# A change to a kernel

A Trainium2 kernel in Tile. Each change is traced through the code before it is run; then its result is given, and at the end why.

## The inputs

From the reference program:

~~~python
D_MODEL = 2048
BATCH = 1
SEQ = 256
DEPTH = 1
N_BRANCH = 4
BRANCH_W = D_MODEL // 4
FOX_HEADS = 8
FOX_HD = BRANCH_W // FOX_HEADS
Q_BLOCK = 128
CONV_W = BRANCH_W
CONV_K = 31
GLA_HEADS = 4
GLA_DK = BRANCH_W // 2
GLA_DV = BRANCH_W
GLA_HK = GLA_DK // GLA_HEADS
GLA_HV = GLA_DV // GLA_HEADS
GLA_RANK = 16
GLA_TEMP = 16.0
GLA_CHUNK = 16
POOL_GROUPS = 4
POOL_GW = BRANCH_W // POOL_GROUPS
POOL_WINDOWS = (2, 4, 8, 16)
D_FF = 5632
FFN_K = 3
EPS = 1e-6
IN_SIZES = (BRANCH_W, BRANCH_W, BRANCH_W, FOX_HEADS,
            2 * CONV_W,
            GLA_DK, GLA_DK, GLA_DV, GLA_RANK, GLA_DV,
            BRANCH_W,
            N_BRANCH * D_MODEL)
D_IN = sum(IN_SIZES)
kernel_name = "hybrid_fox_conformer_gla_pool_block"
_first_inputs = setup_inputs
_narrow_inputs = setup_inputs
~~~

The reference program's inputs, by name, type and shape:

~~~text
x: float32 [1, 256, 2048]
norm1_g: float32 [1, 2048]
w_in: float32 [1, 2048, 12824]
fox_fb: float32 [1, 8]
fox_qg: float32 [1, 64]
fox_kg: float32 [1, 64]
conv_dw: float32 [1, 31, 512]
conv_db: float32 [1, 512]
conv_ln_g: float32 [1, 512]
conv_ln_b: float32 [1, 512]
gla_wa: float32 [1, 16, 256]
gla_ba: float32 [1, 256]
gla_og: float32 [1, 512]
pool_w: float32 [1, 4, 128, 128]
pool_scale: float32 [1, 512]
gate_b: float32 [1, 8192]
w_branch: float32 [1, 4, 512, 2048]
w_out: float32 [1, 2048, 2048]
norm2_g: float32 [1, 2048]
ffn_up: float32 [1, 2048, 11264]
ffn_dw: float32 [1, 3, 11264]
ffn_db: float32 [1, 11264]
ffn_down: float32 [1, 5632, 2048]
~~~

## The kernel

This version passes the check below.

~~~python
from contextlib import ExitStack
import numpy as np
import concourse.bass as bass
import concourse.tile as tile
from concourse import mybir
from concourse._compat import with_exitstack
F32 = mybir.dt.float32
F32R = mybir.dt.float32r
U8 = mybir.dt.uint8
AF = mybir.ActivationFunctionType
ALU = mybir.AluOpType
AX = mybir.AxisListType
PSUM = bass.MemoryType.PSUM
P = 128
S = 256
NT = 2
D = 2048
KT = D // P
BW = 512
NB = 4
DFF = 5632
NPAIR = DFF // BW
FH, FD = 8, 64
GH = 4
CK = 31
EPS = 1e-6
C_FOX, W_FOX = 0, 1544
C_CZ = 1544
C_GQ, C_GK = 2568, 2824
C_GV, W_GLA = 3080, 1040
C_PZ = 4120
C_GT = 4632
LEVELS = (64, 32, 16, 8, 4, 2, 1)
NEG = -1e30
LOAD = 4 * BW
WR = 3
DOWN = (3, 3, 2, 3)
WINDOWS = (2, 4, 8, 16)
K_ID = 0
K_T = 128
K_TLO = K_T + 7 * 128
K_TUP = K_TLO + 128
K_M = K_TUP + 128
K_CB = K_M + 7 * 128
K_RC = K_CB + 256
K_SEL = K_RC + 64
K_MS = K_SEL + 1024
K_ALL = K_MS + 2
def shape_constants():
    c = np.zeros((P, K_ALL), np.float32)
    u = np.arange(P)[:, None]
    t = np.arange(P)[None, :]
    c[:, K_ID : K_ID + P] = u == t
    for i, h in enumerate(LEVELS):
        same = u // h == t // h
        up = (t // h) % 2 == 1
        c[:, K_T + i * P : K_T + (i + 1) * P] = same & np.where(up, u <= t, u > t)
        c[:, K_M + i * P : K_M + (i + 1) * P] = (u // (2 * h) == t // (2 * h)) & ((u // h) % 2 == 0) & up
    c[:, K_TLO : K_TLO + P] = u > t
    c[:, K_TUP : K_TUP + P] = u <= t
    c[:, K_CB + P : K_CB + 2 * P] = np.where(t <= u, 0.0, NEG)
    for g, w in enumerate(WINDOWS):
        c[:, K_RC + 16 * g : K_RC + 16 * (g + 1)] = 1.0 / np.minimum(np.arange(16) + 1, w)
    for h in range(FH):
        for r in (h, FH + h):
            r += 64 * (h % 2)
            c[r, K_SEL + h * P : K_SEL + (h + 1) * P] = 1.0
    for b in (0, 64):
        c[b : b + 8, K_MS + 1] = 1.0
        c[b + 8 : b + 16, K_MS] = 1.0
        c[b + 8 : b + 16, K_MS + 1] = -1.0
    return c
@with_exitstack
def layer(ctx, tc, a):
    nc = tc.nc
    V, A, T = nc.vector, nc.scalar, nc.tensor
    w_in = a["w_in"][0]
    w_out = a["w_out"][0]
    w_branch = a["w_branch"][0]
    ffn_up = a["ffn_up"][0]
    ffn_down = a["ffn_down"][0]
    cst = ctx.enter_context(tc.tile_pool(name="cst", bufs=1))
    wp = ctx.enter_context(tc.tile_pool(name="wp", bufs=3))
    ap_ = ctx.enter_context(tc.tile_pool(name="act", bufs=4))
    accp = ctx.enter_context(tc.tile_pool(name="accp", bufs=4, space=PSUM))
    tpp = ctx.enter_context(tc.tile_pool(name="tpp", bufs=2, space=PSUM))
    mxp = ctx.enter_context(tc.tile_pool(name="mxp", bufs=2, space=PSUM))
    ident = cst.tile([P, P], F32, name="ident")
    A.dma_start(out=ident, in_=a["consts"][:, K_ID : K_ID + P])
    ones = cst.tile([P, P], F32, name="ones")
    V.memset(ones, 1.0)
    vecT = cst.tile([P, 5, P], F32, name="vecT")
    bg = []
    credit = [0.0]
    def pump(ns):
        credit[0] += ns
        while bg and credit[0] > 0:
            try:
                credit[0] -= next(bg[0])
            except StopIteration:
                bg.pop(0)
        if not bg:
            credit[0] = 0.0
    later = []
    def step(ns):
        if later:
            later.pop(0)()
        else:
            pump(ns)
    def flush():
        while later:
            later.pop(0)()
    def drain():
        while bg:
            for _ in bg[0]:
                pass
            bg.pop(0)
        credit[0] = 0.0
    def wtile(name, dt, ks, n, size, bufs=None):
        w = wp.tile([P, size], dt, name=name, bufs=bufs)
        return w[:, : ks * n].rearrange("p (j n) -> p j n", j=ks)
    def units(src, c0, n, nk, ks, ahead):
        for k0 in range(0, nk, ks):
            if k0 % ahead == 0:
                m = min(ahead, nk - k0)
                raw = wtile("wr", F32, m, n, LOAD, WR)
                nc.sync.dma_start(
                    out=raw,
                    in_=src[k0 * P : (k0 + m) * P, c0 : c0 + n].rearrange("(j p) n -> p j n", p=P),
                )
            part = raw[:, k0 % ahead : k0 % ahead + ks]
            hi = wtile("wh", F32R, ks, n, 2 * BW)
            A.copy(out=hi, in_=part)
            lo = wtile("wl", F32R, ks, n, 2 * BW)
            V.tensor_tensor(out=lo, in0=part, in1=hi.bitcast(F32), op=ALU.subtract)
            yield k0, hi, lo
    def prod_tok(src, c0, n, stat, budget=1200.0, tail=False):
        nk = len(stat)
        acc = [accp.tile([P, 512], F32, name="acc") for _ in range(NT)]
        for k0, hi, lo in units(src, c0, n, nk, 2, LOAD // 512):
            for ts in ((0,), (1,)) if tail and k0 + 2 == nk else ((0, 1),):
                for j in range(2):
                    xh, xl = stat[k0 + j]
                    for t in ts:
                        s = slice(t * P, (t + 1) * P)
                        o = acc[t][:, :n]
                        T.matmul(o, xh[:, s], hi[:, j], start=(k0 + j == 0), stop=False)
                        T.matmul(o, xl[:, s], hi[:, j], start=False, stop=False)
                for j in range(2):
                    xh, _ = stat[k0 + j]
                    for t in ts:
                        s = slice(t * P, (t + 1) * P)
                        T.matmul(
                            acc[t][:, :n], xh[:, s], lo[:, j], start=False, stop=(k0 + j == nk - 1)
                        )
            step(budget)
        return acc
    def prod_feat(src, c0, stat, budget=1200.0, ahead=None):
        nk = len(stat)
        acc = [accp.tile([P, 512], F32, name="acc") for _ in range(2)]
        for k0, hi, lo in units(src, c0, 256, nk, 4, ahead or LOAD // 256):
            for j in range(4):
                xh, xl = stat[k0 + j]
                for f in range(2):
                    fs = slice(f * P, (f + 1) * P)
                    o = acc[f][:, :S]
                    T.matmul(o, hi[:, j, fs], xh, start=(k0 + j == 0), stop=False)
                    T.matmul(o, hi[:, j, fs], xl, start=False, stop=False)
            for j in range(4):
                xh, _ = stat[k0 + j]
                for f in range(2):
                    fs = slice(f * P, (f + 1) * P)
                    T.matmul(acc[f][:, :S], lo[:, j, fs], xh, start=False, stop=(k0 + j == nk - 1))
            step(budget)
        return [x[:, :S] for x in acc]
    def rsqrt(pool, ssq, n, scale, tag):
        v = pool.tile([P, n], F32, name=tag + "v", tag=tag + "v")
        V.tensor_scalar(v, ssq, scale, EPS, ALU.mult, ALU.add)
        r = pool.tile([P, n], F32, name=tag + "r", tag=tag + "r")
        A.activation(r, v, AF.Sqrt)
        V.reciprocal(out=r, in_=r)
        e = pool.tile([P, n], F32, name=tag + "e", tag=tag + "e")
        V.tensor_tensor(out=e, in0=v, in1=r, op=ALU.mult)
        V.tensor_tensor(out=e, in0=e, in1=r, op=ALU.mult)
        V.tensor_scalar(e, e, -0.5, 1.5, ALU.mult, ALU.add)
        V.tensor_tensor(out=r, in0=r, in1=e, op=ALU.mult)
        return r
    def split_out(hi, lo, src, scale=None):
        if scale is None:
            A.copy(out=hi, in_=src)
            V.tensor_tensor(out=lo, in0=src, in1=hi.bitcast(F32), op=ALU.subtract)
        else:
            A.activation(hi, src, AF.Identity, scale=scale)
            V.scalar_tensor_tensor(
                out=lo, in0=src, scalar=scale, in1=hi.bitcast(F32), op0=ALU.mult, op1=ALU.subtract
            )
    def act_tiles():
        return (
            ap_.tile([P, 4, S], F32R, name="ah", tag="ah"),
            ap_.tile([P, 4, S], F32R, name="al", tag="al"),
        )
    def transposed(get, scales=None, tiles=None):
        hi, lo = tiles or act_tiles()
        for b in range(2):
            pt = tpp.tile([P, 2, S], F32, name="pt")
            for i in range(2):
                for t in range(NT):
                    T.transpose(pt[:, i, t * P : (t + 1) * P], get(t, 2 * b + i), ident)
            if scales is None:
                split_out(hi[:, 2 * b : 2 * b + 2], lo[:, 2 * b : 2 * b + 2], pt)
            else:
                for i in range(2):
                    split_out(hi[:, 2 * b + i], lo[:, 2 * b + i], pt[:, i], scales[2 * b + i])
        return hi, lo
    def stationary(pairs):
        return [(hi[:, j], lo[:, j]) for hi, lo in pairs for j in range(4)]
    VEC = {}
    with ExitStack() as ph1:
        p1 = ph1.enter_context(tc.tile_pool(name="p1", bufs=1))
        gp = ph1.enter_context(tc.tile_pool(name="gp", bufs=5))
        op_ = ph1.enter_context(tc.tile_pool(name="op", bufs=2))
        rstd = cst.tile([P, NT], F32, name="rstd")
        rbc = cst.tile([P, S], F32, name="rbc")
        y = p1.tile([P, NT, D], F32, name="y")
        xin = a["x"][0].rearrange("(t p) d -> p t d", p=P)
        n1row = p1.tile([16, P], F32, name="n1row")
        A.dma_start(out=n1row, in_=a["norm1_g"][0].rearrange("(r c) -> r c", c=P))
        n1g = p1.tile([P, 16], F32, name="n1g")
        ssq = p1.tile([P, NT, 4], F32, name="ssq")
        hT = [act_tiles() for _ in range(4)]
        hS = stationary(hT)
        def make_h(q):
            qs = slice(q * BW, (q + 1) * BW)
            nc.sync.dma_start(out=y[:, :, qs], in_=xin[:, :, qs])
            if q == 0:
                pv = mxp.tile([P, 512], F32, name="mx")
                T.transpose(pv[:, :16], n1row, ident[:16, :16])
                V.tensor_copy(out=n1g, in_=pv[:, :16])
            transposed(
                lambda t, i: y[:, t, (4 * q + i) * P : (4 * q + i + 1) * P],
                [n1g[:, 4 * q + i : 4 * q + i + 1] for i in range(4)],
                hT[q],
            )
            for t in range(NT):
                sq = gp.tile([P, NT, BW], F32, name="gt")
                A.activation(sq[:, 0], y[:, t, qs], AF.Square, accum_out=ssq[:, t, q : q + 1])
        def make_rstd():
            s1 = p1.tile([P, NT], F32, name="ssq1")
            V.tensor_reduce(out=s1, in_=ssq, axis=AX.X, op=ALU.add)
            V.tensor_copy(out=rstd, in_=rsqrt(p1, s1, NT, 1.0 / D, "x"))
            for t in range(NT):
                rb = p1.tile([P, P], F32, name="rb")
                V.tensor_scalar(rb, ones, rstd[:, t : t + 1], None, ALU.mult)
                pb = mxp.tile([P, 512], F32, name="mx")
                T.matmul(pb[:, :P], rb, ident, start=True, stop=True)
                V.tensor_copy(out=rbc[:, t * P : (t + 1) * P], in_=pb[:, :P])
        def load_vectors(pool):
            vrow = pool.tile([P, 5, P], F32, name="vrow")
            def rows(name, src, tl, r0, r1):
                A.dma_start(out=vrow[r0:r1, tl, :], in_=src)
                VEC[name] = (tl, r0)
            rows("n2", a["norm2_g"][0].rearrange("(r c) -> r c", c=P), 0, 0, 16)
            rows("ps", a["pool_scale"][0].rearrange("(r c) -> r c", c=P), 0, 16, 20)
            rows("og", a["gla_og"][0].rearrange("(r c) -> r c", c=P), 0, 20, 24)
            rows("lg", a["conv_ln_g"][0].rearrange("(r c) -> r c", c=P), 0, 24, 28)
            rows("lb", a["conv_ln_b"][0].rearrange("(r c) -> r c", c=P), 0, 28, 32)
            rows("cb", a["conv_db"][0].rearrange("(r c) -> r c", c=P), 0, 32, 36)
            for r0, nm in ((36, "fox_qg"), (37, "fox_kg")):
                for i in range(2):
                    A.dma_start(out=vrow[r0 : r0 + 1, 0, i * FD : (i + 1) * FD], in_=a[nm])
            VEC["qg"], VEC["kg"] = (0, 36), (0, 37)
            rows("cw", a["conv_dw"][0].rearrange("k (r c) -> (k r) c", c=P), 1, 0, 124)
            fdw = a["ffn_dw"][0].rearrange("k (r c) -> (k r) c", c=P)
            A.dma_start(out=vrow[:, 2, :], in_=fdw[0:128])
            A.dma_start(out=vrow[:, 3, :], in_=fdw[128:256])
            A.dma_start(out=vrow[0:8, 4, :], in_=fdw[256:264])
            VEC["fw"] = (2, 0)
            rows("fb", a["ffn_db"][0].rearrange("(r c) -> r c", c=P), 4, 8, 96)
            for tl, n in ((0, 38), (1, 124), (2, 128), (3, 128), (4, 96)):
                pv = mxp.tile([P, 512], F32, name="mx")
                T.transpose(pv[:, :n], vrow[:n, tl, :], ident[:n, :n])
                V.tensor_copy(out=vecT[:, tl, :n], in_=pv[:, :n])
        def vec(name, i=0):
            tl, r0 = VEC[name]
            q = tl * P + r0 + i
            return vecT[:, q // P, q % P : q % P + 1]
        def o_tiles():
            return (
                op_.tile([P, 4, S], F32R, name="oh", tag="oh"),
                op_.tile([P, 4, S], F32R, name="ol", tag="ol"),
            )
        def z_tok(dst, c0, w, n):
            for b0 in range(0, w, n):
                m = min(n, w - b0)
                acc = prod_tok(w_in, c0 + b0, m, hS)
                for t in range(NT):
                    A.activation(
                        dst[:, t, b0 : b0 + m], acc[t][:, :m], AF.Identity, scale=rstd[:, t : t + 1]
                    )
        def z_feat(dst, c0, scale=None, ahead=None):
            acc = prod_feat(w_in, c0, hS, ahead=ahead)
            for f in range(2):
                if scale is None:
                    V.tensor_tensor(out=dst[f], in0=acc[f], in1=rbc, op=ALU.mult)
                else:
                    V.scalar_tensor_tensor(
                        out=dst[f], in0=acc[f], scalar=scale, in1=rbc, op0=ALU.mult, op1=ALU.mult
                    )
        def gates(n):
            out = []
            for d in range(4):
                bias = gp.tile([P, BW], F32, name="gb", tag="gb", bufs=3)
                col = n * D + d * BW
                nc.sync.dma_start(
                    out=bias, in_=a["gate_b"][0:1, col : col + BW].partition_broadcast(P)
                )
                acc = prod_tok(w_in, C_GT + col, BW, hS)
                g = gp.tile([P, NT, BW], F32, name="gt")
                for t in range(NT):
                    V.scalar_tensor_tensor(
                        out=g[:, t], in0=acc[t], scalar=rstd[:, t : t + 1], in1=bias,
                        op0=ALU.mult, op1=ALU.add,
                    )
                A.activation(g, g, AF.Sigmoid)
                out.append(g)
            return out
        def branch(n, g, oT, first=False, done=None):
            st = stationary([oT])
            for d in range(4):
                acc = prod_tok(w_branch[n], d * BW, BW, st)
                for t in range(NT):
                    yd = y[:, t, d * BW : (d + 1) * BW]
                    if first:
                        V.tensor_tensor(out=yd, in0=acc[t], in1=g[d][:, t], op=ALU.mult)
                    else:
                        V.tensor_tensor(out=g[d][:, t], in0=acc[t], in1=g[d][:, t], op=ALU.mult)
                        V.tensor_tensor(out=yd, in0=yd, in1=g[d][:, t], op=ALU.add)
                if done is not None:
                    done(d)
        def bcast(ap, dim, n):
            ap = ap.unsqueeze(dim)
            shape = list(ap.shape)
            shape[dim] = n
            return ap.to_broadcast(shape)
        def pool_branch(pp, pw, sA, oT):
            s0, s1 = sA
            sm = pp.tile([P, 4, S], F32, name="pmix")
            for g in range(4):
                src, dst = (s0, s1)
                for i in range(g + 1):
                    sh = 1 << i
                    V.tensor_tensor(
                        out=dst[:, 16:], in0=src[:, g, 16:] if i == 0 else src[:, 16:],
                        in1=src[:, g, 16 - sh : 16 + S - sh] if i == 0 else src[:, 16 - sh : 16 + S - sh],
                        op=ALU.add,
                    )
                    src, dst = dst, (s1 if dst is not s1 else pool_tmp)
                    yield 340
                V.tensor_tensor(
                    out=sm[:, g, 0:16], in0=src[:, 16:32], in1=rc[:, 16 * g : 16 * g + 16], op=ALU.mult
                )
                V.tensor_tensor(
                    out=sm[:, g, 0:16], in0=sm[:, g, 0:16], in1=s0[:, g, 16:32], op=ALU.subtract
                )
                V.scalar_tensor_tensor(
                    out=sm[:, g, 16:], in0=src[:, 32:], scalar=1.0 / WINDOWS[g], in1=s0[:, g, 32:],
                    op0=ALU.mult, op1=ALU.subtract,
                )
                yield 600
            for g in range(4):
                pm = mxp.tile([P, 512], F32, name="mx")
                T.matmul(pm[:, :S], pw[:, g], sm[:, g], start=True, stop=True)
                split_out(oT[0][:, g], oT[1][:, g], pm[:, :S], vec("ps", g))
                yield 340
        def conv_branch(pp, up, gt, oT):
            A.activation(gt, gt, AF.Sigmoid)
            V.tensor_tensor(out=up[:, :, CK - 1 :], in0=up[:, :, CK - 1 :], in1=gt, op=ALU.mult)
            yield 1100
            acc = pp.tile([P, 4, S], F32, name="cacc")
            for j in range(CK):
                for c in range(4):
                    if j == 0:
                        V.tensor_scalar(
                            acc[:, c], up[:, c, 0:S], vec("cw", c), vec("cb", c), ALU.mult, ALU.add
                        )
                    else:
                        V.scalar_tensor_tensor(
                            out=acc[:, c], in0=up[:, c, j : j + S], scalar=vec("cw", 4 * j + c),
                            in1=acc[:, c], op0=ALU.mult, op1=ALU.add,
                        )
                    yield 340
            nrm = pp.tile([P, NT, BW], F32, name="cnrm")
            for t in range(NT):
                pt = mxp.tile([P, 512], F32, name="mx")
                for c in range(4):
                    T.transpose(pt[:, c * P : (c + 1) * P], acc[:, c, t * P : (t + 1) * P], ident)
                st = pp.tile([P, 6], F32, name="cst6", bufs=2)
                V.bn_stats(out=st, in_=pt)
                mv = pp.tile([P, 2], F32, name="cmv", bufs=2)
                V.bn_aggr(out=mv, in_=st)
                r = rsqrt(pp, mv[:, 1:2], 1, 1.0, f"cv{t}")
                V.tensor_scalar(nrm[:, t], pt, mv[:, 0:1], r, ALU.subtract, ALU.mult)
                yield 2000
            for b in range(2):
                pt = mxp.tile([P, 512], F32, name="mx")
                ov = pp.tile([P, 2, S], F32, name="cov", bufs=2)
                for i in range(2):
                    c = 2 * b + i
                    for t in range(NT):
                        T.transpose(
                            pt[:, i * S + t * P : i * S + (t + 1) * P],
                            nrm[:, t, c * P : (c + 1) * P], ident,
                        )
                    A.activation(
                        ov[:, i], pt[:, i * S : (i + 1) * S], AF.Silu, bias=vec("lb", c), scale=vec("lg", c)
                    )
                split_out(oT[0][:, 2 * b : 2 * b + 2], oT[1][:, 2 * b : 2 * b + 2], ov)
                yield 700
        def logsig(pp, src, n, tag):
            e = pp.tile([P, n], F32, name=tag + "e")
            A.activation(e, src, AF.Abs)
            A.activation(e, e, AF.Exp, scale=-1.0)
            A.activation(e, e, AF.Ln, bias=1.0)
            return e
        def gla_branch(pp, zc, gqT, gkT, tms, msk, wab, oT):
            aug = pp.tile([32, S], F32, name="aug")
            V.memset(aug, 1.0)
            pa = mxp.tile([P, 512], F32, name="mx")
            for t in range(NT):
                T.transpose(pa[:16, t * P : (t + 1) * P], zc[:, t, 512:528], ident)
            V.tensor_copy(out=aug[0:16], in_=pa[:16, :S])
            lh = pp.tile([P, NT, 256], F32R, name="lh")
            ll = pp.tile([P, NT, 256], F32R, name="ll")
            pl = mxp.tile([P, 512], F32, name="mx")
            for t in range(NT):
                T.matmul(
                    pl[:, t * 256 : (t + 1) * 256], aug[0:17, t * P : (t + 1) * P], wab[0:17],
                    start=True, stop=True,
                )
            e = logsig(pp, pl, 512, "gl")
            la = pp.tile([P, 512], F32, name="la")
            V.tensor_scalar(la, pl, 0.0, 1.0 / 16.0, ALU.min, ALU.mult)
            V.scalar_tensor_tensor(
                out=la, in0=e, scalar=-1.0 / 16.0, in1=la, op0=ALU.mult, op1=ALU.add
            )
            split_out(lh.rearrange("p t d -> p (t d)"), ll.rearrange("p t d -> p (t d)"), la)
            yield 2500
            sr = pp.tile([P, NT, BW], F32, name="sr")
            A.activation(sr, zc[:, :, 528:1040], AF.Sigmoid)
            V.tensor_tensor(out=sr, in0=sr, in1=zc[:, :, 528:1040], op=ALU.mult)
            yield 1100
            go = pp.tile([P, NT, BW], F32, name="go")
            gss = pp.tile([P, NT * GH], F32, name="gss")
            X = pp.tile([P, 2, NT, 8, P], F32, name="gx")
            for dt in range(2):
                ds = slice(dt * P, (dt + 1) * P)
                for t in range(NT):
                    for b in range(2):
                        px = mxp.tile([P, 512], F32, name="mx")
                        if b == 0:
                            parts = ((px, tms[:, 0:512]),)
                        else:
                            parts = (
                                (px[:, 0:384], tms[:, 512:896]),
                                (px[:, 384:512], tms[:, 896 + t * P : 896 + (t + 1) * P]),
                            )
                        for o, m in parts:
                            T.matmul(o, lh[:, t, ds], m, start=True, stop=False)
                            T.matmul(o, ll[:, t, ds], m, start=False, stop=True)
                        A.activation(
                            X[:, dt, t, 4 * b : 4 * b + 4].rearrange("p l s -> p (l s)"), px, AF.Exp
                        )
                yield 300
            for li, h in enumerate(LEVELS):
                xv = X[:, :, :, li].rearrange("p d t (b u h) -> p (d t) b u h", u=2, h=h)
                for u_, src in ((1, gqT), (0, gkT)):
                    sv = src.rearrange("p d (t b u h) -> p (d t) b u h", t=NT, u=2, h=h)
                    V.tensor_tensor(
                        out=xv[:, :, :, u_], in0=xv[:, :, :, u_], in1=sv[:, :, :, u_], op=ALU.mult
                    )
                yield 700
            for t, src in ((0, gkT), (1, gqT)):
                V.tensor_tensor(
                    out=X[:, :, t, 7], in0=X[:, :, t, 7], in1=src[:, :, t * P : (t + 1) * P], op=ALU.mult
                )
            yield 700
            at = pp.tile([P, 2, 4, P], F32, name="at")
            ao = pp.tile([P, 2, 2, P], F32, name="ao")
            for li in (7, 0, 1, 2, 3, 4, 5, 6):
                for h in range(2):
                    hs = slice(h * 64, (h + 1) * 64)
                    ps = mxp.tile([P, 512], F32, name="mx")
                    for dt in range(2):
                        for t in range(NT):
                            q = 2 * dt + t
                            if li == 7:
                                l_, r_ = (x[hs, dt, t * P : (t + 1) * P] for x in (gkT, gqT))
                            else:
                                l_ = r_ = X[hs, dt, t, li]
                            T.matmul(ps[:, q * P : (q + 1) * P], l_, r_, start=True, stop=True)
                    pv_ = ps.rearrange("p (q s) -> p q s", q=4)
                    if li == 7:
                        V.tensor_tensor(out=at[:, h], in0=pv_, in1=bcast(ident, 1, 4), op=ALU.mult)
                    else:
                        V.copy_predicated(at[:, h], bcast(msk[:, li * P : (li + 1) * P], 1, 4), pv_)
                    yield 620
            for h in range(2):
                hs = slice(h * 64, (h + 1) * 64)
                ps = mxp.tile([P, 512], F32, name="mx")
                for dt in range(2):
                    T.matmul(
                        ps[:, dt * P : (dt + 1) * P], X[hs, dt, 0, 7], X[hs, dt, 1, 7], start=True, stop=True
                    )
                A.copy(out=ao[:, h], in_=ps[:, :256].rearrange("p (d s) -> p d s", d=2))
            for dt in range(2):
                po = mxp.tile([P, 512], F32, name="mx")
                for t in range(NT):
                    for h in range(2):
                        c = (2 * dt + h) * P
                        o = po[:, (2 * t + h) * P : (2 * t + h + 1) * P]
                        if t == 1:
                            T.matmul(o, ao[:, h, dt], zc[:, 0, c : c + P], start=True, stop=False)
                        T.matmul(o, at[:, h, 2 * dt + t], zc[:, t, c : c + P], start=(t == 0), stop=True)
                for t in range(NT):
                    for h in range(2):
                        q = GH * t + 2 * dt + h
                        A.activation(
                            go[:, t, (2 * dt + h) * P : (2 * dt + h + 1) * P],
                            po[:, (2 * t + h) * P : (2 * t + h + 1) * P],
                            AF.Square, accum_out=gss[:, q : q + 1],
                        )
                A.copy(
                    out=go[:, :, dt * 256 : (dt + 1) * 256], in_=po.rearrange("p (t c) -> p t c", t=NT)
                )
                yield 100
            r = rsqrt(pp, gss, NT * GH, 1.0 / P, "gr")
            for t in range(NT):
                gv = go[:, t].rearrange("p (h d) -> p h d", h=GH)
                V.tensor_tensor(
                    out=gv, in0=gv, in1=bcast(r[:, t * GH : (t + 1) * GH], 2, P), op=ALU.mult
                )
            V.tensor_tensor(out=go, in0=go, in1=sr, op=ALU.mult)
            yield 3000
            yield from o_transposed(go, oT, [vec("og", c) for c in range(4)])
        def o_transposed(src, oT, scales=None):
            for b in range(2):
                pt = mxp.tile([P, 512], F32, name="mx")
                for i in range(2):
                    for t in range(NT):
                        c = 2 * b + i
                        T.transpose(
                            pt[:, i * S + t * P : i * S + (t + 1) * P],
                            src[:, t, c * P : (c + 1) * P], ident,
                        )
                if scales is None:
                    split_out(
                        oT[0][:, 2 * b : 2 * b + 2], oT[1][:, 2 * b : 2 * b + 2],
                        pt.rearrange("p (i s) -> p i s", i=2),
                    )
                else:
                    for i in range(2):
                        c = 2 * b + i
                        split_out(oT[0][:, c], oT[1][:, c], pt[:, i * S : (i + 1) * S], scales[c])
                yield 700
        def fox_branch(pp, za, fb, sel, cb, msel, oT):
            rq = pp.tile([P, NT * 16], F32, name="fss")
            for t in range(NT):
                sq = pp.tile([P, 1024], F32, name="fsq")
                A.activation(sq, za[:, t, 0:1024], AF.Square)
                V.tensor_reduce(
                    out=rq[:, t * 16 : (t + 1) * 16], in_=sq.rearrange("p (h d) -> p h d", d=FD),
                    axis=AX.X, op=ALU.add,
                )
                yield 1200
            r = rsqrt(pp, rq, NT * 16, 1.0 / FD, "fr")
            for t in range(NT):
                zv = za[:, t, 0:1024].rearrange("p (h d) -> p h d", d=FD)
                V.tensor_tensor(
                    out=zv, in0=zv, in1=bcast(r[:, t * 16 : (t + 1) * 16], 2, FD), op=ALU.mult
                )
                yield 1200
            qs = pp.tile([P, 1], F32, name="fqs")
            V.tensor_scalar(qs, vec("qg"), vec("kg"), FD**-0.5, ALU.mult, ALU.mult)
            qkT = pp.tile([P, 4, 2, S], F32, name="fqk")
            for pr in range(4):
                pt = mxp.tile([P, 512], F32, name="mx")
                for i in range(2):
                    for t in range(NT):
                        T.transpose(
                            pt[:, i * S + t * P : i * S + (t + 1) * P],
                            za[:, t, i * 512 + pr * P : i * 512 + (pr + 1) * P], ident,
                        )
                A.activation(qkT[:, pr, 0], pt[:, 0:S], AF.Identity, scale=qs)
                V.tensor_copy(out=qkT[:, pr, 1], in_=pt[:, S : 2 * S])
                yield 340
            lf = pp.tile([P, NT, 8], F32, name="flf")
            for t in range(NT):
                V.tensor_tensor(out=lf[:, t], in0=za[:, t, 1536:1544], in1=fb, op=ALU.add)
            lff = lf.rearrange("p t h -> p (t h)")
            e = logsig(pp, lff, 16, "fl")
            V.tensor_scalar(lff, lff, 0.0, None, ALU.min)
            V.tensor_tensor(out=lff, in0=lff, in1=e, op=ALU.subtract)
            nlf = pp.tile([P, NT, P], F32, name="fnl")
            V.memset(nlf, 0.0)
            for i in (0, 8, 64, 72):
                V.tensor_scalar(nlf[:, :, i : i + 8], lf, -1.0, None, ALU.mult)
            yield 900
            pc = mxp.tile([P, 512], F32, name="mx")
            for t in range(NT):
                o = pc[:, 8 * t : 8 * t + 8]
                if t:
                    T.matmul(o, ones, lf[:, 0], start=True, stop=False)
                T.matmul(o, tri, lf[:, t], start=(t == 0), stop=True)
            ct = pp.tile([P, NT * 8], F32, name="fct")
            V.tensor_copy(out=ct, in_=pc[:, 0:16])
            pn = mxp.tile([P, 512], F32, name="mx")
            for t in range(NT):
                o = pn[:, t * P : (t + 1) * P]
                if t:
                    T.matmul(o, nlf[:, 0], ones, start=True, stop=False)
                T.matmul(o, nlf[:, t], tri, start=(t == 0), stop=True)
            ch = pp.tile([P, S], F32R, name="fch")
            V.tensor_copy(out=ch, in_=pn[:, :S])
            cm = pp.tile([P, S], F32, name="fcm")
            V.tensor_scalar(cm, ch.bitcast(F32), msel[:, 1:2], None, ALU.mult)
            cr = pp.tile([P, S], F32R, name="fcr")
            V.scalar_tensor_tensor(
                out=cr, in0=pn[:, :S], scalar=msel[:, 0:1], in1=cm, op0=ALU.mult, op1=ALU.add
            )
            yield 1200
            fo = pp.tile([P, NT, BW], F32, name="fo")
            for t in range(NT):
                w = P * (t + 1)
                for hf in range(2):
                    sc = pp.tile([P, 4, S], F32, name="fsc", bufs=2)
                    nh = 4 // (t + 1)
                    for h2 in range(t + 1):
                        ps = mxp.tile([P, 512], F32, name="mx")
                        for i in range(nh):
                            hl = h2 * nh + i
                            h = 2 * hl + hf
                            hs = slice(hf * 64, hf * 64 + 64)
                            o = ps[:, i * w : (i + 1) * w]
                            T.matmul(
                                o, qkT[hs, h // 2, 0, t * P : (t + 1) * P], qkT[hs, h // 2, 1, 0:w],
                                start=True, stop=False,
                            )
                            T.matmul(o, sel[hs, h], cr[hs, 0:w], start=False, stop=True)
                            V.scalar_tensor_tensor(
                                out=sc[:, hl, :w], in0=o, scalar=ct[:, 8 * t + h : 8 * t + h + 1],
                                in1=cb[:, S - w :], op0=ALU.add, op1=ALU.add,
                            )
                        yield 900
                    mx = pp.tile([P, 4], F32, name="fmx", bufs=2)
                    V.tensor_reduce(out=mx, in_=sc[:, :, :w], axis=AX.X, op=ALU.max)
                    V.tensor_scalar(mx, mx, -1.0, None, ALU.mult)
                    sm = pp.tile([P, 4], F32, name="fsm", bufs=2)
                    for hl in range(4):
                        A.activation(
                            sc[:, hl, :w], sc[:, hl, :w], AF.Exp, bias=mx[:, hl : hl + 1],
                            accum_out=sm[:, hl : hl + 1],
                        )
                    V.reciprocal(out=sm, in_=sm)
                    yield 700 * (t + 1)
                    pT = pp.tile([P, NT, 4, P], F32, name="fpT", bufs=2)
                    for s_ in range(t + 1):
                        pt = mxp.tile([P, 512], F32, name="mx")
                        for hl in range(4):
                            T.transpose(
                                pt[:, hl * P : (hl + 1) * P], sc[:, hl, s_ * P : (s_ + 1) * P], ident
                            )
                        A.copy(out=pT[:, s_].rearrange("p h t -> p (h t)"), in_=pt)
                    po = mxp.tile([P, 512], F32, name="mx")
                    for hl in range(4):
                        h = 2 * hl + hf
                        for s_ in range(t + 1):
                            T.matmul(
                                po[:, hl * FD : (hl + 1) * FD], pT[:, s_, hl],
                                za[:, s_, 1024 + h * FD : 1024 + (h + 1) * FD],
                                start=(s_ == 0), stop=(s_ == t),
                            )
                    V.tensor_tensor(
                        out=fo[:, t].rearrange("p (h u d) -> p h u d", u=2, d=FD)[:, :, hf],
                        in0=po[:, 0:256].rearrange("p (h d) -> p h d", d=FD),
                        in1=bcast(sm, 2, FD), op=ALU.mult,
                    )
                    yield 400
            yield from o_transposed(fo, oT)
        tri = cst.tile([P, P], F32, name="tri")
        A.dma_start(out=tri, in_=a["consts"][:, K_TUP : K_TUP + P])
        rc = cst.tile([P, 64], F32, name="rc")
        A.dma_start(out=rc, in_=a["consts"][:, K_RC : K_RC + 64])
        with tc.tile_pool(name="pDB", bufs=1) as pp:
            up = pp.tile([P, 4, CK - 1 + S], F32, name="up")
            V.memset(up[:, :, 0 : CK - 1], 0.0)
            gt = pp.tile([P, 4, S], F32, name="cgt")
            make_h(0)
            later += [lambda q=q: make_h(q) for q in range(1, 4)] + [make_rstd]
            later.append(lambda: load_vectors(pp))
            for b in range(2):
                z_feat(
                    [up[:, 2 * b + i, CK - 1 :] for i in range(2)], C_CZ + 256 * b, ahead=4 if b == 0 else None
                )
            for b in range(2):
                z_feat([gt[:, 2 * b + i] for i in range(2)], C_CZ + 512 + 256 * b)
            oB = o_tiles()
            bg.append(conv_branch(pp, up, gt, oB))
            pw = pp.tile([P, 4, P], F32, name="pw")
            A.dma_start(out=pw, in_=a["pool_w"][0].rearrange("g c d -> c g d"))
            s0 = pp.tile([P, 4, 16 + S], F32, name="s0")
            V.memset(s0[:, :, 0:16], 0.0)
            s1 = pp.tile([P, 16 + S], F32, name="s1")
            V.memset(s1[:, 0:16], 0.0)
            pool_tmp = pp.tile([P, 16 + S], F32, name="s2")
            V.memset(pool_tmp[:, 0:16], 0.0)
            for b in range(2):
                z_feat([s0[:, 2 * b + i, 16:] for i in range(2)], C_PZ + 256 * b)
            oD = o_tiles()
            bg.insert(0, pool_branch(pp, pw, (s0, s1), oD))
            g = gates(3)
            branch(3, g, oD, first=True)
            drain()
        with tc.tile_pool(name="pC", bufs=1) as pp:
            stg = pp.tile([P, 2, NT, 8, P], F32, name="gx").rearrange("p d t l s -> p (d t l s)")[:, : 16 * P]
            A.dma_start(out=stg, in_=a["consts"][:, K_T : K_T + 16 * P])
            tms = pp.tile([P, 9 * P], F32R, name="tms")
            A.copy(out=tms, in_=stg[:, : 9 * P])
            msk = pp.tile([P, 7 * P], U8, name="msk")
            A.copy(out=msk, in_=stg[:, 9 * P :])
            wab = pp.tile([32, 256], F32, name="wab")
            A.dma_start(out=wab[0:16], in_=a["gla_wa"][0])
            A.dma_start(out=wab[16:17], in_=a["gla_ba"])
            gqT = pp.tile([P, 2, S], F32, name="gqT")
            gkT = pp.tile([P, 2, S], F32, name="gkT")
            zc = pp.tile([P, NT, W_GLA], F32, name="zc")
            z_feat([gqT[:, i] for i in range(2)], C_GQ, scale=64**-0.5)
            z_feat([gkT[:, i] for i in range(2)], C_GK)
            z_tok(zc, C_GV, W_GLA, 348)
            oC = o_tiles()
            bg.append(gla_branch(pp, zc, gqT, gkT, tms, msk, wab, oC))
            g = gates(1)
            branch(1, g, oB)
            drain()
        with tc.tile_pool(name="pA", bufs=1) as pp:
            za = pp.tile([P, NT, W_FOX], F32, name="za")
            fb = pp.tile([P, 8], F32, name="fb")
            A.dma_start(out=fb, in_=a["fox_fb"].partition_broadcast(P))
            cb = pp.tile([P, S], F32, name="cb")
            A.dma_start(out=cb, in_=a["consts"][:, K_CB : K_CB + S])
            sst = pp.tile([P, 1024], F32, name="sst")
            A.dma_start(out=sst, in_=a["consts"][:, K_SEL : K_SEL + 1024])
            sel = pp.tile([P, 8, P], F32R, name="sel")
            A.copy(out=sel.rearrange("p h t -> p (h t)"), in_=sst)
            msel = pp.tile([P, 2], F32, name="msel")
            A.dma_start(out=msel, in_=a["consts"][:, K_MS : K_MS + 2])
            z_tok(za, C_FOX, W_FOX, 386)
            oA = o_tiles()
            bg.append(fox_branch(pp, za, fb, sel, cb, msel, oA))
            g = gates(2)
            branch(2, g, oC)
            g = gates(0)
            drain()
            yT = []
            branch(
                0, g, oA,
                done=lambda d: yT.append(
                    transposed(lambda t, i: y[:, t, (4 * d + i) * P : (4 * d + i + 1) * P])
                ),
            )
    p2 = ctx.enter_context(tc.tile_pool(name="p2", bufs=1))
    x2 = p2.tile([P, NT, D], F32, name="x2")
    nc.sync.dma_start(out=x2, in_=a["x"][0].rearrange("(t p) d -> p t d", p=P))
    yS = stationary(yT)
    hp = ctx.enter_context(tc.tile_pool(name="hp", bufs=4))
    h2S = []
    ss2 = p2.tile([P, NT, 4], F32, name="ss2")
    for d in range(4):
        acc = prod_tok(w_out, d * BW, BW, yS)
        for t in range(NT):
            xd = x2[:, t, d * BW : (d + 1) * BW]
            V.tensor_tensor(out=xd, in0=acc[t], in1=xd, op=ALU.add)
        hi = hp.tile([P, 4, S], F32R, name="h2h", tag="h2h")
        lo = hp.tile([P, 4, S], F32R, name="h2l", tag="h2l")
        for b in range(2):
            pt = tpp.tile([P, 2, S], F32, name="pt")
            for i in range(2):
                c = 4 * d + 2 * b + i
                for t in range(NT):
                    T.transpose(pt[:, i, t * P : (t + 1) * P], x2[:, t, c * P : (c + 1) * P], ident)
            for i in range(2):
                c = 4 * d + 2 * b + i
                split_out(hi[:, 2 * b + i], lo[:, 2 * b + i], pt[:, i], vec("n2", c))
        h2S += stationary([(hi, lo)])
        for t in range(NT):
            sq = p2.tile([P, BW], F32, name="sq2", bufs=2)
            A.activation(
                sq, x2[:, t, d * BW : (d + 1) * BW], AF.Square, accum_out=ss2[:, t, d : d + 1]
            )
    s2 = p2.tile([P, NT], F32, name="s2s")
    V.tensor_reduce(out=s2, in_=ss2, axis=AX.X, op=ALU.add)
    rstd2 = rsqrt(p2, s2, NT, 1.0 / D, "x2")
    up_ = ctx.enter_context(tc.tile_pool(name="fu", bufs=2))
    def half(pair, is_v, u):
        acc = prod_tok(ffn_up, (NPAIR if is_v else 0) * BW + pair * BW, BW, h2S)
        pu = up_.tile([P, NT, BW], F32, name="pu")
        for t in range(NT):
            A.activation(pu[:, t], acc[t], AF.Identity, scale=rstd2[:, t : t + 1])
        def conv(b):
            pt = tpp.tile([P, 2, S], F32, name="pt")
            for i in range(2):
                c = 2 * b + i
                for t in range(NT):
                    T.transpose(pt[:, i, t * P : (t + 1) * P], pu[:, t, c * P : (c + 1) * P], ident)
            for i in range(2):
                c = 2 * b + i
                ch = (NPAIR if is_v else 0) * 4 + pair * 4 + c
                A.activation(
                    u[:, c], pt[:, i], AF.Identity, bias=vec("fb", ch), scale=vec("fw", 2 * 88 + ch)
                )
                for sh, tap in ((1, 1), (2, 0)):
                    V.scalar_tensor_tensor(
                        out=u[:, c, sh:], in0=pt[:, i, : S - sh], scalar=vec("fw", tap * 88 + ch),
                        in1=u[:, c, sh:], op0=ALU.mult, op1=ALU.add,
                    )
                if not is_v:
                    A.activation(u[:, c], u[:, c], AF.Silu)
        later.extend([lambda: conv(0), lambda: conv(1)])
    def pair_up(pair):
        ua = up_.tile([P, 4, S], F32, name="ua")
        uv = up_.tile([P, 4, S], F32, name="uv")
        hi, lo = act_tiles()
        half(pair, False, ua)
        half(pair, True, uv)
        def glu():
            V.tensor_tensor(out=uv, in0=ua, in1=uv, op=ALU.mult)
            split_out(hi, lo, uv)
        later.append(glu)
        return hi, lo
    out = a["out"][0].rearrange("(t p) d -> p t d", p=P)
    def down(pairs, tiles, last):
        st = stationary(tiles)
        w = ffn_down[pairs[0] * BW : (pairs[-1] + 1) * BW]
        for d in range(4):
            ds = slice(d * BW, (d + 1) * BW)
            acc = prod_tok(w, d * BW, BW, st, tail=last and d == 3)
            for t in range(NT):
                V.tensor_tensor(out=x2[:, t, ds], in0=acc[t], in1=x2[:, t, ds], op=ALU.add)
                if last:
                    nc.sync.dma_start(out=out[:, t, ds], in_=x2[:, t, ds])
    pending = None
    p0 = 0
    for size in DOWN:
        pairs = list(range(p0, p0 + size))
        p0 += size
        tiles = []
        for i, pr in enumerate(pairs):
            tiles.append(pair_up(pr))
            if i == 0 and pending is not None:
                down(*pending, False)
        pending = (pairs, tiles)
    down(*pending, True)
_INS = [
    "x", "norm1_g", "w_in", "fox_fb", "fox_qg", "fox_kg", "conv_dw", "conv_db", "conv_ln_g", "conv_ln_b",
    "gla_wa", "gla_ba", "gla_og", "pool_w", "pool_scale", "gate_b", "w_branch", "w_out", "norm2_g",
    "ffn_up", "ffn_dw", "ffn_db", "ffn_down",
]
def kernel(**inputs):
    import concourse.bacc as bacc
    from concourse.bass_utils import run_bass_kernel_spmd
    nc = bacc.Bacc("TRN2", target_bir_lowering=False, num_devices=1)
    given = {n: np.ascontiguousarray(inputs[n]) for n in _INS}
    given["consts"] = shape_constants()
    arrays, args = {}, {}
    for n, v in given.items():
        arrays[f"in_{n}"] = v
        args[n] = nc.dram_tensor(f"in_{n}", v.shape, mybir.dt.from_np(v.dtype), kind="ExternalInput").ap()
    args["out"] = nc.dram_tensor("out", (1, S, D), F32, kind="ExternalOutput").ap()
    with tile.TileContext(nc) as tc:
        layer(tc, args)
    r = run_bass_kernel_spmd(nc, [arrays], core_ids=[0])
    return r.results[0]["out"]
~~~

## The check

Each version is built for the chip and then run in the instruction-level simulator with its race detector on. The run must end, and the outputs must be finite and agree with the reference within bounds. A version can fail by a data race, a semaphore race, a deadlock, NaN or inf, wrong values, a read of memory that it has not written, or a refusal by the build. The simulator fills memory that was never written with NaN and refuses most reads of bytes that still belong to an earlier tile. Tile gives a tile its slot at its first write; tiles of one tag take their slots in the order in which the code first writes them, while other ready work may be reordered; a deadlock over slots is found when the kernel is built.

## Change 1, to the kernel above

~~~diff
--- before.py
+++ after.py
@@ -104,12 +104,14 @@
     later = []
     def step(ns):
         if later:
-            later.pop(0)()
+            f = later.pop(0)
+            if f is not None:
+                f()
         else:
             pump(ns)
     def flush():
         while later:
-            later.pop(0)()
+            step(0)
     def drain():
         while bg:
             for _ in bg[0]:
@@ -119,25 +121,32 @@
     def wtile(name, dt, ks, n, size, bufs=None):
         w = wp.tile([P, size], dt, name=name, bufs=bufs)
         return w[:, : ks * n].rearrange("p (j n) -> p j n", j=ks)
-    def units(src, c0, n, nk, ks, ahead):
-        for k0 in range(0, nk, ks):
-            if k0 % ahead == 0:
-                m = min(ahead, nk - k0)
+    def units(src, c0, n, sizes, ahead):
+        k0 = have = 0
+        for i, ks in enumerate(sizes):
+            if k0 == have:
+                m = 0
+                for q in sizes[i:]:
+                    if m and m + q > ahead:
+                        break
+                    m += q
                 raw = wtile("wr", F32, m, n, LOAD, WR)
                 nc.sync.dma_start(
                     out=raw,
                     in_=src[k0 * P : (k0 + m) * P, c0 : c0 + n].rearrange("(j p) n -> p j n", p=P),
                 )
-            part = raw[:, k0 % ahead : k0 % ahead + ks]
+                base, have = k0, k0 + m
+            part = raw[:, k0 - base : k0 - base + ks]
             hi = wtile("wh", F32R, ks, n, 2 * BW)
             A.copy(out=hi, in_=part)
             lo = wtile("wl", F32R, ks, n, 2 * BW)
             V.tensor_tensor(out=lo, in0=part, in1=hi.bitcast(F32), op=ALU.subtract)
             yield k0, hi, lo
+            k0 += ks
     def prod_tok(src, c0, n, stat, budget=1200.0, tail=False):
         nk = len(stat)
         acc = [accp.tile([P, 512], F32, name="acc") for _ in range(NT)]
-        for k0, hi, lo in units(src, c0, n, nk, 2, LOAD // 512):
+        for k0, hi, lo in units(src, c0, n, [2] * (nk // 2), LOAD // 512):
             for ts in ((0,), (1,)) if tail and k0 + 2 == nk else ((0, 1),):
                 for j in range(2):
                     xh, xl = stat[k0 + j]
@@ -155,22 +164,22 @@
                         )
             step(budget)
         return acc
-    def prod_feat(src, c0, stat, budget=1200.0, ahead=None):
+    def prod_feat(src, c0, stat, acc=None, sizes=(4,) * 4, ahead=LOAD // 256, budget=1200.0):
         nk = len(stat)
-        acc = [accp.tile([P, 512], F32, name="acc") for _ in range(2)]
-        for k0, hi, lo in units(src, c0, 256, nk, 4, ahead or LOAD // 256):
-            for j in range(4):
+        acc = acc or [accp.tile([P, 512], F32, name="acc") for _ in range(2)]
+        for k0, hi, lo in units(src, c0, len(acc) * P, sizes, ahead):
+            nj = hi.shape[1]
+            for j in range(nj):
                 xh, xl = stat[k0 + j]
-                for f in range(2):
+                for f, o in enumerate(acc):
                     fs = slice(f * P, (f + 1) * P)
-                    o = acc[f][:, :S]
-                    T.matmul(o, hi[:, j, fs], xh, start=(k0 + j == 0), stop=False)
-                    T.matmul(o, hi[:, j, fs], xl, start=False, stop=False)
-            for j in range(4):
+                    T.matmul(o[:, :S], hi[:, j, fs], xh, start=(k0 + j == 0), stop=False)
+                    T.matmul(o[:, :S], hi[:, j, fs], xl, start=False, stop=False)
+            for j in range(nj):
                 xh, _ = stat[k0 + j]
-                for f in range(2):
+                for f, o in enumerate(acc):
                     fs = slice(f * P, (f + 1) * P)
-                    T.matmul(acc[f][:, :S], lo[:, j, fs], xh, start=False, stop=(k0 + j == nk - 1))
+                    T.matmul(o[:, :S], lo[:, j, fs], xh, start=False, stop=(k0 + j == nk - 1))
             step(budget)
         return [x[:, :S] for x in acc]
     def rsqrt(pool, ssq, n, scale, tag):
@@ -230,8 +239,8 @@
         hT = [act_tiles() for _ in range(4)]
         hS = stationary(hT)
         def make_h(q):
-            qs = slice(q * BW, (q + 1) * BW)
-            nc.sync.dma_start(out=y[:, :, qs], in_=xin[:, :, qs])
+            for qs in (slice(q * BW + i * 256, q * BW + (i + 1) * 256) for i in range(2)):
+                nc.sync.dma_start(out=y[:, :, qs], in_=xin[:, :, qs])
             if q == 0:
                 pv = mxp.tile([P, 512], F32, name="mx")
                 T.transpose(pv[:, :16], n1row, ident[:16, :16])
@@ -241,9 +250,12 @@
                 [n1g[:, 4 * q + i : 4 * q + i + 1] for i in range(4)],
                 hT[q],
             )
+        def make_ssq(q):
             for t in range(NT):
                 sq = gp.tile([P, NT, BW], F32, name="gt")
-                A.activation(sq[:, 0], y[:, t, qs], AF.Square, accum_out=ssq[:, t, q : q + 1])
+                A.activation(
+                    sq[:, 0], y[:, t, q * BW : (q + 1) * BW], AF.Square, accum_out=ssq[:, t, q : q + 1]
+                )
         def make_rstd():
             s1 = p1.tile([P, NT], F32, name="ssq1")
             V.tensor_reduce(out=s1, in_=ssq, axis=AX.X, op=ALU.add)
@@ -251,9 +263,9 @@
             for t in range(NT):
                 rb = p1.tile([P, P], F32, name="rb")
                 V.tensor_scalar(rb, ones, rstd[:, t : t + 1], None, ALU.mult)
-                pb = mxp.tile([P, 512], F32, name="mx")
-                T.matmul(pb[:, :P], rb, ident, start=True, stop=True)
-                V.tensor_copy(out=rbc[:, t * P : (t + 1) * P], in_=pb[:, :P])
+                pb = tpp.tile([P, 2, S], F32, name="pt")
+                T.matmul(pb[:, 0, :P], rb, ident, start=True, stop=True)
+                V.tensor_copy(out=rbc[:, t * P : (t + 1) * P], in_=pb[:, 0, :P])
         def load_vectors(pool):
             vrow = pool.tile([P, 5, P], F32, name="vrow")
             def rows(name, src, tl, r0, r1):
@@ -297,15 +309,16 @@
                     A.activation(
                         dst[:, t, b0 : b0 + m], acc[t][:, :m], AF.Identity, scale=rstd[:, t : t + 1]
                     )
-        def z_feat(dst, c0, scale=None, ahead=None):
-            acc = prod_feat(w_in, c0, hS, ahead=ahead)
-            for f in range(2):
+        def z_evac(dst, acc, scale=None):
+            for o, p in zip(dst, acc):
                 if scale is None:
-                    V.tensor_tensor(out=dst[f], in0=acc[f], in1=rbc, op=ALU.mult)
+                    V.tensor_tensor(out=o, in0=p, in1=rbc, op=ALU.mult)
                 else:
                     V.scalar_tensor_tensor(
-                        out=dst[f], in0=acc[f], scalar=scale, in1=rbc, op0=ALU.mult, op1=ALU.mult
-                    )
+                        out=o, in0=p, scalar=scale, in1=rbc, op0=ALU.mult, op1=ALU.mult
+                    )
+        def z_feat(dst, c0, scale=None):
+            z_evac(dst, prod_feat(w_in, c0, hS), scale)
         def gates(n):
             out = []
             for d in range(4):
@@ -695,12 +708,15 @@
             V.memset(up[:, :, 0 : CK - 1], 0.0)
             gt = pp.tile([P, 4, S], F32, name="cgt")
             make_h(0)
-            later += [lambda q=q: make_h(q) for q in range(1, 4)] + [make_rstd]
+            later += [lambda: make_h(1), None, lambda: make_h(2), None, lambda: make_h(3)]
+            acc = prod_feat(
+                w_in, C_CZ, hS, [p.tile([P, 512], F32, name=n) for p, n in ((accp, "acc"), (mxp, "mx")) for _ in range(2)],
+                sizes=(1, 1) + (2,) * 7, ahead=2,
+            )
+            flush()
+            later += [lambda q=q: (make_ssq(q), make_ssq(q + 1)) for q in (0, 2)] + [make_rstd]
+            later.append(lambda: z_evac([up[:, c, CK - 1 :] for c in range(4)], acc))
             later.append(lambda: load_vectors(pp))
-            for b in range(2):
-                z_feat(
-                    [up[:, 2 * b + i, CK - 1 :] for i in range(2)], C_CZ + 256 * b, ahead=4 if b == 0 else None
-                )
             for b in range(2):
                 z_feat([gt[:, 2 * b + i] for i in range(2)], C_CZ + 512 + 256 * b)
             oB = o_tiles()
~~~

### Trace

1. The hunks in diff order.
 - `step`/`flush`: entries of `later` may be `None`; `flush` calls `step(0)`.
 - `units`: takes a list `sizes`; load size `m`, `base`, `have` and `k0` are computed from it. Tags wr, wh, wl.
 - `prod_tok`: passes `[2] * (nk // 2)`.
 - `prod_feat`: optional `acc` list, `sizes`, `ahead`; weight width `len(acc) * P`.
 - `make_h`: two DMAs of 256 columns each; the squares move to `make_ssq` (tag gt, `ssq`).
 - `make_rstd`: the broadcast product moves from tag mx to tag pt.
 - `z_feat`: split into `z_evac` plus `prod_feat`.
 - Main block: a first product of 512 features into two acc and two mx tiles, then a new `later` order.

2. `units` for the new call: sizes (1,1,2,2,2,2,2,2,2), which sum to 16, n=512, ahead=2. Trip 0: `k0 == have` (0==0); m goes 1, then 2, then 2+2>2 breaks. The raw view takes 2*512=1024 of 2048 elements. base=0, have=2, part = raw[:,0:1]. Trip 1: k0=1, no load, part = raw[:,1:2]. Trip 2: k0=2=have, m: first q=2, next 4>2 breaks; have=4. Last trip: k0=14, m=2 because the list ends. Rows 14*128 to 16*128=2048 are inside w_in. The wh and wl views take 512 or 1024 elements of 2*BW=1024. Every part lies inside the loaded piece.

3. Does `units` still give the old loads to the other callers? For `prod_tok`, ahead = 2048//512 = 4 and nk is 16, 4, 12 or 8. With nk=12 the list is six twos: m=4 at k0=0, 4, 8, the same as `min(ahead, nk - k0)`. With nk=4, one load of 4. Odd nk does not arise, as stationary lists hold 4 per pair. For default `prod_feat`, ahead=8, sizes of 4: two loads of 8*256=2048 elements, exactly LOAD. `k0` is yielded before `k0 += ks`, so `k0 + 2 == nk` in the tail test keeps its meaning.

4. `prod_feat` indices. `nj = hi.shape[1]` is the j dimension of the "p j n" view, 1 or 2 in the new call and 4 by default. `fs` for f=3 is 384:512, inside n=512. `start=(k0 + j == 0)` holds once per tile, on the first matmul of each f with xh; the xl matmul follows with start False. `stop` holds at k=15 in the lo loop. Each acc and mx tile is [128,512] F32, 2048 bytes, a full bank. The Trainium skill's PSUM page says a `first_mm` clears the whole bank on the written quadrants; could one group clear another's bits? The four groups sit in four separate banks, so no. The PSUM total is 4 acc + 2 pt + 2 mx = 8 banks, unchanged.

5. Are the stationary pairs written before the matmuls that read them? `make_h(0)` fills k 0..3 before the call. After unit 0 (k=0), step pops `make_h(1)`, k 4..7. After unit 1 (k=1): None. After unit 2 (k=2,3): `make_h(2)`, k 8..11. Unit 3 reads k=4,5, already written; its step pops None. Unit 4 reads 6,7; then `make_h(3)`, k 12..15. Unit 5 reads 8,9; unit 7 reads 12,13. Every read follows its write in the code. After that `later` is empty, and `step` calls `pump` with `bg` empty, which only zeroes credit. The `flush()` finds nothing left.

6. Can the two held mx tiles cause a deadlock? mxp has bufs=2. First writes of tag mx: pv in `make_h(0)`, then acc[2] and acc[3] in unit 0. pv is released by `V.tensor_copy(out=n1g...)`, which depends only on the n1row DMA, ident and the transpose, so acc[3] gets its slot. The next mx first write must come after acc[2] or acc[3] is released. `make_h(1..3)` use only tpp, since `if q == 0` guards pv. `make_ssq` uses no PSUM. `make_rstd` would be the danger: it now has `pb = tpp.tile([P, 2, S], F32, name="pt")`, not mx. `load_vectors` takes mx, but is queued after the `z_evac` lambda. The cycle "z_evac needs rbc, rbc needs an mx slot" is thus not formed.

7. Slots of acc: the new product holds 2 of 4. The following `z_feat` for gt, b=0, takes the other two. Its four steps pop in turn: ssq 0 and 1; ssq 2 and 3; `make_rstd`; `z_evac` for up. That frees the first two. Then `z_evac` for gt b=0 is written, after `make_rstd`, so rbc holds its values. b=1 takes the freed two slots, with `load_vectors` as its first step. Neither product waits on a slot whose release is written after its own first matmul.

8. tpp: `make_rstd` writes pt tiles whose reader is the copy to rbc; earlier pt tiles are released by `split_out`, which needs the transposes and n1g but no rbc. The view `pb[:, 0, :P]` is 128 contiguous columns at the bank's start; matmul writes and VectorE reads them, which the Trainium skill's PSUM table allows. `rb` (bufs 1) is released by its matmul each trip.

9. The squares. Does `make_ssq` read y before something overwrites it? The calls cover q=0,1 then q=2,3; all run in the first gt product. The first write over y is in `branch(3, ..., first=True)`, much later. All eight columns of `ssq` (2 t by 4 q) are written before `V.tensor_reduce` in `make_rstd`. `make_h`'s slices are q*512 to +256 and +256 to +512, covering exactly what `transposed` and `make_ssq` read, on both sides of each split.

10. Closures. `lambda: z_evac([...], acc)` reads `acc` of `layer` when called. Is it rebound before step 4? `prod_feat`, `z_tok`, `gates` and `branch` have their own `acc`; the `layer` name is next bound in the w_out loop, after the lambda has run. `q=q` is bound by default. The comprehension's `p, n` stay local; it yields accp, accp, mxp, mxp under names acc and mx, and the rest of the file uses those names as tags.

11. Values: C_CZ=1544 with 512 columns gives features 1544..2055, the same as the two old blocks at 1544 and 1800; f maps to up[:, f]. `up[:, c, CK - 1 :]` is 256 long against acc[:, :256] and rbc's 256; one PSUM input and one SBUF input for VectorE. The gt blocks at 2056 and 2312 are unchanged. `zip` covers four pairs here, two elsewhere. Remaining `z_feat` calls pass only `scale`, never `ahead`.

12. The background: `bg.append(conv_branch...)` comes after both gt products, so `load_vectors` (first step of b=1) has filled `VEC` and vecT and up is evacuated. No SBUF tile has been added or enlarged.

13. Weighing: no fault was found. The riskiest new access is the holding of both mx banks across `make_rstd`; it is closed by `pb = tpp.tile([P, 2, S], F32, name="pt")` together with `load_vectors` queued behind `z_evac`. The forecast is that the version passes.

Verdict before the run: it passes the check (chance of passing: 93 in 100).

### Result

The version passed the check.

## Why change 1 passed

A near version deadlocked:

~~~text
DeadlockException: Deadlock detected!
Tile rb_629 (needed by I-630, InstTensorScalarPtr from kernel.py::265) is waiting for a slot of tag 'rb' (without tag= or offset=, a tile's tag is its name) of pool 'p1' (bufs=1); all of that tag's slots are held by rb_624.
Tile gb_1572 (needed by I-1573, InstDMACopy from kernel.py::327) is waiting for a slot of tag 'gb' (without tag= or offset=, a tile's tag is its name) of pool 'gp' (bufs=3); all of that tag's slots are held by gb_1037, gb_1228, gb_1400.
[cut]
~~~

From that version to this one:

~~~diff
--- before.py
+++ after.py
@@ -264,7 +264,7 @@
                 rb = p1.tile([P, P], F32, name="rb")
                 V.tensor_scalar(rb, ones, rstd[:, t : t + 1], None, ALU.mult)
-                pb = mxp.tile([P, 512], F32, name="mx")
-                T.matmul(pb[:, :P], rb, ident, start=True, stop=True)
-                V.tensor_copy(out=rbc[:, t * P : (t + 1) * P], in_=pb[:, :P])
+                pb = tpp.tile([P, 2, S], F32, name="pt")
+                T.matmul(pb[:, 0, :P], rb, ident, start=True, stop=True)
+                V.tensor_copy(out=rbc[:, t * P : (t + 1) * P], in_=pb[:, 0, :P])
         def load_vectors(pool):
             vrow = pool.tile([P, 5, P], F32, name="vrow")
@@ -715,5 +715,5 @@
             )
             flush()
-            later += [lambda q=q: make_ssq(q) for q in range(4)] + [make_rstd]
+            later += [lambda q=q: (make_ssq(q), make_ssq(q + 1)) for q in (0, 2)] + [make_rstd]
             later.append(lambda: z_evac([up[:, c, CK - 1 :] for c in range(4)], acc))
             later.append(lambda: load_vectors(pp))
~~~

The rule comes from the code and the message: tag `mx` has two slots (`mxp`, bufs=2), and a slot frees only when its tile's last access, here a read, has finished. The 512-column product holds both slots as its third and fourth accumulators. Their only reader is `z_evac` for `up`, which needs `rbc`, and `rbc` is written by `make_rstd`. A `make_rstd` that itself takes an `mx` tile therefore waits on its own result.

The near version did this with `pb = mxp.tile([P, 512], F32, name="mx")`. The first `rb` could not be released, because the matmul that reads it had no bank for its output. That matches the message: `rb_629` waits for the slot held by `rb_624`, with bufs=1. The `gb` line is most likely a later consequence.

The passing line is `pb = tpp.tile([P, 2, S], F32, name="pt")`. Older `pt` tiles are freed by `split_out`, which needs no `rbc`. `load_vectors`, the next user of `mx`, is queued behind `z_evac`.

The second differing hunk guards something else. With four separate `make_ssq` entries, the four steps of the first `gt` product would be used up before `make_rstd`, so that product's `z_evac` would be written before `rbc` had values. Pairing the squares puts `make_rstd` third. The deadlock hid this ordering fault; its own outcome was not run.

On a chip. No chip run of this version is shown, and a pass in the simulator leaves that open.

The trace in hindsight. The forecast was right. Step 6 decided it: it named the cycle from `z_evac` through `rbc` to an `mx` slot and the `tpp` line that breaks it. The near version's message confirms that danger. Step 7 recounted the four steps of the first `gt` product as two pairs of squares, `make_rstd`, then the evacuation, which also closes the order of the `rbc` write and read. Recounted: 4 + 2 + 2 = 8 banks, nine units over k 0 to 15, features 1544 to 2055. The pass settles the doubts over slots of `acc`, `mx` and `pt` when the kernel is built.

To carry over. When a product borrows every slot of a PSUM tag and its evacuation is deferred, check that nothing the evacuation depends on takes a slot of that tag after the product's tiles have taken theirs. Also count the product's steps, to see that the deferred producer is written before each reader of its result.
